# A change to a kernel

A Trainium2 kernel in raw Bass. Each change is traced through the code before it is run; then its result is given, and at the end why.

## The inputs

From the reference program:

~~~python
D_MODEL = 1024
BATCH = 1
SEQ = 2048
DEPTH = 1
DEC_BATCH = 1
DEC_SEQ = 32
PAST_LEN = 128
CHUNK = 64
QBLK = 128
MIX_WIDTH = D_MODEL
MLA_HEADS = 8
MLA_NOPE = 64
MLA_ROPE = 32
MLA_V = 64
Q_LORA = 384
KV_LORA = 256
ROPE_BASE = 10000.0
MLA_OUT = MLA_HEADS * MLA_V
MLA_IN = Q_LORA + KV_LORA + MLA_ROPE
MLA_SCALE = (MLA_NOPE + MLA_ROPE) ** -0.5
RWKV_HEADS = 8
RWKV_N = 64
RWKV_DIM = RWKV_HEADS * RWKV_N
DECAY_LORA = 64
AAA_LORA = 64
GATE_LORA = 128
RWKV_IN = 3 * RWKV_DIM + DECAY_LORA + AAA_LORA + GATE_LORA
IN_WIDTH = MLA_IN + RWKV_IN
N_GROUPS = 4
EXPERTS_PER_GROUP = 8
N_EXPERTS = N_GROUPS * EXPERTS_PER_GROUP
TOP_K = 2
D_EXPERT = 256
MOE_BLK = 256
LN_EPS = 1e-5
RMS_EPS = 1e-6
GN_EPS = 64e-5
NEG_INF = -1e30
DN_ALPHA = (2 * DEPTH) ** 0.25
DN_BETA = (8 * DEPTH) ** -0.25
kernel_name = "hybrid_mla_rwkv7_hmoe_stream_step"
F32 = jnp.float32
~~~

The reference program's inputs, by name, type and shape:

~~~text
x_prompt: float32 [1, 2048, 1024]
x_sample: float32 [1, 32, 1024]
cache_ckv: float32 [1, 1, 128, 256]
cache_kpe: float32 [1, 1, 128, 32]
state_wkv: float32 [1, 1, 8, 64, 64]
state_shift: float32 [1, 1, 1792]
w_in: float32 [1, 1024, 2464]
q_norm_g: float32 [1, 384]
kv_norm_g: float32 [1, 256]
w_uq: float32 [1, 384, 8, 96]
w_ukv: float32 [1, 256, 8, 128]
mu_shift: float32 [1, 1792]
w0: float32 [1, 512]
w2: float32 [1, 64, 512]
a0: float32 [1, 512]
a2: float32 [1, 64, 512]
g2: float32 [1, 128, 512]
k_k: float32 [1, 512]
k_a: float32 [1, 512]
r_k: float32 [1, 8, 64]
lnx_g: float32 [1, 512]
lnx_b: float32 [1, 512]
w_o: float32 [1, 1024, 1024]
ln1_g: float32 [1, 1024]
ln1_b: float32 [1, 1024]
w_gr: float32 [1, 1024, 4]
b_gr: float32 [1, 4]
w_er: float32 [1, 1024, 32]
b_er: float32 [1, 32]
w_eg: float32 [1, 32, 1024, 256]
w_eu: float32 [1, 32, 1024, 256]
w_ed: float32 [1, 32, 256, 1024]
ln2_g: float32 [1, 1024]
ln2_b: float32 [1, 1024]
~~~

## The kernel

This version passes the check below. Parts that the changes do not touch are left out, as marked.

~~~python
from contextlib import ExitStack
import numpy as np
import concourse.bass as bass
from concourse import mybir
F32 = mybir.dt.float32
I32 = mybir.dt.int32
ALU = mybir.AluOpType
ACT = mybir.ActivationFunctionType
AX = mybir.AxisListType
P = 128
D = 1024
SEQ, DEC, PAST = 2048, 32, 128
NT = SEQ // P + 1
TOK = NT * P
H = 8
# ... lines 16 to 23 left out
NG, EPG, FE = 4, 8, 256
NE = NG * EPG
NR = NG + NE
ASSIGN = 2 * (SEQ + DEC)
NBLK = (ASSIGN + NE * (P - 1)) // P
SLOTS = 4
# ... lines 30 to 118 left out
class Steps:
    def __init__(self, nc, ctx, name, names=None):
        self.sem = ctx.enter_context(nc.semaphore(name))
# ... lines 122 to 127 left out
    def whole(self):
        assert self.seen == self.per, (self.name, self.seen, self.per)
        self.seen = 0
    def done(self, turn, name):
        return self.per * (turn + 1) + self.names.index(name) + 1
class Dmas:
    def __init__(self, nc, ctx, name, n, start=0):
        self.sem = ctx.enter_context(nc.semaphore(name))
# ... lines 136 to 155 left out
    def do(self, ins, name):
        self.own.mark(ins, name)
        self.eng.wait_ge(self.own.sem, self.own.done(self.i, name))
# ... lines 159 to 177 left out
def woven(eng, count, a_steps, b_steps, front, back, order):
# ... lines 179 to 193 left out
    with eng.Fori(0, count - 1) as i:
        gens, turns = {}, []
# ... lines 196 to 205 left out
def layered(eng, count, stages, order):
    for _, _, steps, _ in stages:
# ... lines 208 to 210 left out
    def once(i):
        gens, turns = {}, []
# ... lines 213 to 232 left out
def bc(ap, n):
    return ap.unsqueeze(2).to_broadcast([ap.shape[0], ap.shape[1], n])
def bm(ap, n):
    return ap.unsqueeze(1).to_broadcast([ap.shape[0], n, ap.shape[1]])
def mixer(nc, io, scr):
    with ExitStack() as ctx:
        def sb(name, shape, dt=F32):
            return ctx.enter_context(nc.sbuf_tensor("mx_" + name, shape, dt))
# ... lines 241 to 248 left out
        ident = sb("ident", [P, P])
        cst = sb("cst", [P, 7, 64])
# ... lines 251 to 262 left out
        keep, shift0 = first[:, 0:1], first[:, 1:]
# ... lines 264 to 298 left out
        L, T = (sb(name, [P, 8, 64]) for name in "LT")
# ... lines 300 to 311 left out
        ones = sb("ones", [P, P])
# ... lines 313 to 316 left out
        ten, vec, act, pol = B["tensor"], B["vector"], B["scalar"], B["gpsimd"]
        oten, ovec, oact = (Steps(nc, ctx, "heads_" + n) for n in ("tensor", "vector", "scalar"))
        consts = Dmas(nc, ctx, "mx_consts", 13)
        w_part = [ctx.enter_context(nc.semaphore(f"mx_w_part{k}")) for k in range(5)]
        setup = ctx.enter_context(nc.semaphore("mx_setup"))
        passed = ctx.enter_context(nc.semaphore("mx_passed"))
        first_x, first_xT = (ctx.enter_context(nc.semaphore("mx_first_" + n)) for n in ("x", "xT"))
        biases = ctx.enter_context(nc.semaphore("mx_biases"))
        selected = ctx.enter_context(nc.semaphore("mx_selected"))
# ... lines 326 to 332 left out
        block = ctx.enter_context(nc.Block())
# ... lines 334 to 418 left out
        def _(g):
            for buf, val in ((cum, 0.0), (pr, 0.0), (S, 0.0), (ones, 1.0)):
                g.memset(buf[:], val).then_inc(setup, 1)
            g.wait_ge(setup, 4)
            g.wait_ge(consts.sem, consts.done(0))
            g.tensor_tensor(sel[:, 0:32], ident[:, 0:32], ident[:, 32:64], ALU.add).then_inc(selected, 1)
            for k in (2, 3):
                g.wait_ge(selected, k - 1)
                g.tensor_tensor(sel[:, 0:32], sel[:, 0:32], ident[:, 32 * k:32 * k + 32], ALU.add).then_inc(selected, 1)
            g.wait_ge(selected, 3)
            g.tensor_copy(sel[:, 32:48], sel[:, 16:32]).then_inc(selected, 1)
            g.tensor_copy(sel[:, 48:64], sel[:, 0:16]).then_inc(selected, 1)
            def rwkv(t):
                t.w(act, "exp_pos")
                t.w(vec, "u_r")
                t.w0(ten, "y1")
                t.do(g.tensor_tensor(AR[:, :, :, 1, :], halves(u[:, 0:4, :]), ep[:, :, :, 1:65], ALU.mult), "r_hat")
                t.w(vec, "kk_normed")
                t.do(g.tensor_tensor(t1[:], u[:, 0:4, :], kh[:], ALU.mult), "rk")
                t.do(g.tensor_tensor(t1[:], t1[:], bc(rkc, P), ALU.mult), "rkr")
                t.w(vec, "BB1")
                t.do(g.tensor_tensor(U, U, bm(one64[:], 8), ALU.add), "U_start")
                yield
            layered(g, NT, (("b", 1, pol, rwkv),), "")
        @block.scalar
        def _(a):
            a.wait_ge(consts.sem, consts.done(0))
# ... lines 446 to 574 left out
        def _(pe):
            pe.wait_ge(consts.sem, consts.done(0))
# ... lines 577 to 657 left out
            blocks = [(4 * c + q, q, slice(64 * c, 64 * c + 64), hs) for c in range(2) for q, _, hs in heads]
# ... lines 659 to 818 left out
        def _(v):
            v.wait_ge(consts.sem, consts.done(0))
# ... lines 821 to 858 left out
            def rwkv(t):
# ... lines 860 to 921 left out
                def pair(b):
# ... lines 923 to 983 left out
def attention(nc, io, scr):
# ... lines 985 to 990 left out
    def groups(j):
# ... lines 992 to 996 left out
    place = {c: n for n, c in enumerate(chunks)}
# ... lines 998 to 1001 left out
    def ends(n):
        return n == count - 1 or chunks[n + 1][:2] != chunks[n][:2]
    pairs = [(j, g, s) for j in range(NT) for g in range(len(groups(j))) for s in range(groups(j)[g][1])]
# ... lines 1005 to 1049 left out
    with ExitStack() as ctx:
        def sb(name, shape, dt=F32):
            return ctx.enter_context(nc.sbuf_tensor("at_" + name, shape, dt))
        bank = [ctx.enter_context(nc.psum_tensor(f"at_bank{b}", [P, 512], F32)) for b in range(8)]
        ident = sb("ident", [P, P])
# ... lines 1055 to 1065 left out
        ones = sb("ones", [P, 64])
# ... lines 1067 to 1072 left out
        ten, vec, act, pol = (Steps(nc, ctx, "attention_" + n, names) for n, names in (
            ("tensor", ten_names), ("vector", vec_names), ("scalar", act_names), ("gpsimd", pol_names)))
        latents = Dmas(nc, ctx, "at_latents", 10)
        setup = ctx.enter_context(nc.semaphore("at_setup"))
# ... lines 1077 to 1079 left out
        block = ctx.enter_context(nc.Block())
        turns = H // 2
# ... lines 1082 to 1084 left out
        @block.sync
        def _(sp):
            n = SEQ
            lt = scr["ckvT"].rearrange("(c p) n -> p c n", p=P)
# ... lines 1089 to 1091 left out
            for h, r in ((0, slice(NOPE, QK)), (1, slice(32, 64))):
                sp.dma_start(kT[h][r, 0:n], scr["kpeT"][:, 0:n]).then_inc(latents.sem, 16)
                sp.dma_start(kT[h][r, n:n + P], io["past_kpeT"]).then_inc(latents.sem, 16)
                sp.dma_start(kT[h][r, n + P:n + 2 * P], scr["kpeT"][:, n:n + P]).then_inc(latents.sem, 16)
            sp.dma_start(ident[:], io["ident"]).then_inc(latents.sem, 16)
            sp.sem_inc(o_out.sem, 16)
            last_scores = f"S{count - 1}"
            def loads(t, woven_in):
                t.ahead((ten, "V4", -1), (ten, last_scores, -1))
                i = t.i if isinstance(t.i, int) else sp.snap(t.i)
                heads = [bass.ds(2 * t.i + h if isinstance(t.i, int) else sp.snap(t.i * 2 + h), 1) for h in range(2)]
                yield
                t.w0(ten, "V4")
                for h, one in enumerate(heads):
# ... lines 1106 to 1109 left out
                q0, q1 = (scr["qT"][x].rearrange("a d n -> d (a n)") for x in heads)
# ... lines 1111 to 1113 left out
            def stores(t, woven_in):
                t.ahead((vec, last_out, 0))
                rows = bass.ds(t.i * P if isinstance(t.i, int) else sp.snap(t.i * P), P)
                yield
                t.w(vec, last_out)
                o_out.go(sp.dma_start(attnT[rows, :], o_sb[:].rearrange("p a n -> p (a n)")))
            woven(sp, turns, None, None, loads, stores, "abab")
            sp.wait_ge(o_out.sem, o_out.done(turns - 1))
        @block.gpsimd
        def _(g):
            g.memset(sums[:], 0.0).then_inc(setup, 1)
            g.memset(mx[:], -3e38).then_inc(setup, 1)
            g.memset(zero[:], 0.0).then_inc(setup, 1)
            g.memset(ones[:], 1.0).then_inc(setup, 1)
            g.memset(kT[1][0:32, :], 0.0).then_inc(setup, 1)
            g.memset(qT[1][0:32, :], 0.0).then_inc(setup, 1)
            g.wait_ge(setup, 6)
            def turn(t):
                for n in range(count):
                    wd, corner = width(n)
                    if corner:
                        if n >= NP:
                            t.w(ten, f"PT{n - NP}")
                        else:
                            t.w0(ten, f"PT{last_use[n]}")
                        t.mark(g.tensor_tensor(PQ[0:64, n % NP, wd - 64:wd], zero[0:64, :], zero[0:64, :], ALU.add), f"corner{n}")
            engine_loop(g, pol, turns, turn)
        @block.scalar
        def _(a):
# ... lines 1143 to 1174 left out
            engine_loop(a, act, turns, turn)
        @block.tensor
        def _(pe):
            pe.wait_ge(latents.sem, latents.done(0))
            pe.wait_ge(setup, 6)
            def scores(t, n):
                j, h, gi = chunks[n]
                k0 = groups(j)[gi][0]
# ... lines 1183 to 1187 left out
            def transposes(t, n):
# ... lines 1189 to 1194 left out
                for c in range(0, wd, P):
                    rows = min(P, wd - c)
                    ins = pe.transpose(bank[SB + n % TB][0:rows, c:c + P], PQ[:, n % NP, c:c + rows], ident[:, :])
                t.mark(ins, f"PT{n}")
            def values(t):
                for j in range(NT):
                    gs = groups(j)
                    for gi, (k0, k, last) in enumerate(gs):
                        m0, m1 = place[j, 0, gi], place[j, 1, gi]
# ... lines 1204 to 1209 left out
                        for s in range(k):
                            rows = last if s == k - 1 else P
                            end = gi == len(gs) - 1 and s == k - 1
                            for h, m in ((0, m0), (1, m1)):
                                ins = pe.matmul(bank[7][64 * h:64 * h + 64, 0:P], vals[0:rows, k0 + s, 64 * h:64 * h + 64],
                                                PT[0:rows, m % NPT, s, :], start=(gi == 0 and s == 0), stop=end)
# ... lines 1216 to 1218 left out
            def row_rec(t, j):
                t.w(vec, f"rec_wide{j}_1")
                t.mark(pe.transpose(bank[7][:, P:2 * P], wide[:].rearrange("p a n -> p (a n)"), ident[:, :]), f"recT{j}")
# ... lines 1222 to 1257 left out
            engine_loop(pe, ten, turns, turn)
        @block.vector
        def _(v):
            v.wait_ge(setup, 6)
            def maxima(t, n):
# ... lines 1263 to 1266 left out
                if corner:
                    v.tensor_reduce(mx[64:P, 0:1], b[64:P, wd - 64:wd], AX.X, ALU.max)
                    wd -= 64
                elif j == NT - 1:
                    v.tensor_reduce(mx[64:P, 0:1], b[64:P, 0:64], AX.X, ALU.max)
                t.do(v.tensor_reduce(mx[:, 1 + gi:2 + gi], b[:, 0:wd], AX.X, ALU.max), f"max{n}")
                if ends(n):
                    one = nm[:, j, h:h + 1]
                    t.do(v.tensor_reduce(one, mx[:, 0:2 + gi], AX.X, ALU.max, negate=True), f"rowmax{j}_{h}")
                    t.mark(v.tensor_scalar(nms[:, j, h:h + 1], one, SCALE, None, ALU.mult), f"negmax{j}_{h}")
            def row_sum(t, n):
                j, h, gi = chunks[n]
                t.w(act, f"exp{n}")
                t.do(v.tensor_reduce(total[:], sums[:, j, h, 0:2 + gi], AX.X, ALU.add), f"sum{j}_{h}")
# ... lines 1281 to 1286 left out
                t.mark(v.tensor_scalar(wide[:, h, :], ones[:], rec[:, 0:1], None, ALU.mult), f"rec_wide{j}_{h}")
# ... lines 1288 to 1292 left out
            def turn(t):
# ... lines 1294 to 1300 left out
                for n in range(steps + 1):
                    if n + AHEAD < count:
                        maxima(t, n + AHEAD)
                    if sum_names(n):
                        row_sum(t, n - LAG + 1)
                    if n - 1 in row_end:
                        output(t, row_end[n - 1])
                    if n < count:
                        t.w(ten, f"PT{n}")
                        if n >= NPT:
                            j, _, g = chunks[n - NPT]
                            t.w(ten, f"PV{j}_{g}")
                        wd, _ = width(n)
                        full, rest = wd // P, wd % P
                        b = bank[SB + n % TB]
                        ins = v.tensor_copy(PT[:, n % NPT, 0:full, :], b[:, 0:full * P].rearrange("p (a n) -> p a n", a=full))
                        if rest:
                            ins = v.tensor_copy(PT[0:rest, n % NPT, full, :], b[0:rest, full * P:(full + 1) * P])
# ... lines 1319 to 1325 stand in the diff
    with ExitStack() as ctx:
        def sb(name, shape, dt=F32):
            return ctx.enter_context(nc.sbuf_tensor("ro_" + name, shape, dt))
        bank = [ctx.enter_context(nc.psum_tensor(f"ro_bank{b}", [P, 512], F32)) for b in range(8)]
        b4 = [b[:, :].rearrange("p (a n) -> p a n", a=4) for b in bank]
        w_o = sb("w_o", [P, KC, D])
        w_r = sb("w_r", [P, KC, NR])
        rows = sb("rows", [P, 2, D])
        small = sb("small", [P, NR + NG + EPG])
        bias, prio4, prio8 = small[:, 0:NR], small[:, NR:NR + NG], small[:, NR + NG:]
        ident = sb("ident", [P, P])
        eps = sb("eps", [P, 1])
        vcol = sb("vcol", [P, NT])
        mix_a = sb("mix_a", [P, 4, P])
        mix_r = sb("mix_r", [P, 4, P])
        x = sb("x", [P, D])
        r = sb("r", [P, D])
        n = sb("n", [P, D])
        h = sb("h", [P, D])
        ha = sb("ha", [P, D])
        blank = sb("blank", [P, D])
# ... lines 1347 to 1353 left out
        ing = sb("ing", [P, NT, NE])
# ... lines 1355 to 1359 left out
        chosen = ctx.enter_context(nc.semaphore("ro_chosen"))
        exps = ctx.enter_context(nc.semaphore("ro_exps"))
        consts = Dmas(nc, ctx, "ro_consts", 7)
# ... lines 1363 to 1368 left out
        blanked = ctx.enter_context(nc.semaphore("ro_blanked"))
        block = ctx.enter_context(nc.Block())
        @block.sync
        def _(sp):
            for dst, src, k in ((w_o, io["w_o"], KC), (w_r, io["w_r"], KC)):
                sp.dma_start(dst[:], src.rearrange("p (a n) -> p a n", a=k)).then_inc(consts.sem, 16)
            sp.dma_start(rows[:], io["ln1"].rearrange("(o a) n -> o a n", o=1).to_broadcast([P, 2, D])).then_inc(consts.sem, 16)
            sp.dma_start(small[:], io["small"].to_broadcast([P, NR + NG + EPG])).then_inc(consts.sem, 16)
            sp.dma_start(ident[:], io["ident"]).then_inc(consts.sem, 16)
            sp.dma_start(eps[:], io["eps"]).then_inc(consts.sem, 16)
            sp.dma_start(vcol[:], io["vcol"]).then_inc(consts.sem, 16)
# ... lines 1380 to 1382 left out
            for name in ("hx", "acc"):
                blank_out.go(sp.dma_start(scr[name][TOK:TOK + P, :], blank[:]))
            def tile(t):
                static = isinstance(t.i, int)
                return (bass.ds(t.i * P if static else sp.snap(t.i * P), P), bass.ds(t.i if static else sp.snap(t.i), 1))
            def proj(t, woven_in):
# ... lines 1389 to 1392 left out
                mix_in.go(sp.dma_start(mix_r[:], scr["rwT"].rearrange("(c p) n -> p c n", p=P)[:, :, col]))
# ... lines 1394 to 1397 left out
            def route(t, woven_in):
# ... lines 1399 to 1402 left out
                h_out.go(sp.dma_start(scr["hx"][col, :], h[:]))
                t.w(bact, "scaled")
                acc_out.go(sp.dma_start(scr["acc"][col, :], ha[:]))
# ... lines 1406 to 1409 left out
        @block.gpsimd
        def _(g):
            g.memset(blank[:], 0.0).then_inc(blanked, 1)
            g.wait_ge(consts.sem, consts.done(0))
            def proj(t, woven_in):
                t.w(avec, "gain")
                t.w0(bten, "h_T1")
                t.w0(bact, "scaled")
                t.left(h_out)
                t.mark(g.tensor_tensor(h[:], n[:], rows[:, 1, :], ALU.add), "h")
                yield
            woven(g, NT, apol, None, proj, None, "")
        @block.scalar
        def _(a):
            a.wait_ge(consts.sem, consts.done(0))
            def proj(t, woven_in):
                yield
                t.w(avec, "stats")
                t.mark(a.activation(rstd[:], mv[:, 1:2], ACT.Sqrt, bias=eps[:, 0:1]), "root")
                t.w(avec, "shift")
                t.w0(apol, "h")
                t.mark(a.activation(n[:], r[:], ACT.Identity, bias=nmr[:, 0:1], scale=rstd[:, 0:1]), "normed")
            def route(t, woven_in):
                t.w(apol, "h")
                t.left(acc_out)
                t.mark(a.activation(ha[:], h[:], ACT.Copy, scale=ALPHA), "scaled")
                for k in range(2):
                    t.w(bten, f"h_T{k}")
                    t.mark(a.activation(hT[:, 4 * k:4 * k + 4, :], b4[3 + k], ACT.Copy), f"h_T{k}")
                yield
            woven(a, NT, aact, bact, proj, route, "aba")
            a.wait_ge(chosen, 2)
            a.activation(eg[:], eg[:], ACT.Exp).then_inc(exps, 1)
            a.wait_ge(chosen, ROUTE_GAP)
            a.activation(one[:, 4, :], one[:, 3, :], ACT.Exp).then_inc(exps, 1)
        @block.tensor
        def _(pe):
            pe.wait_ge(consts.sem, consts.done(0))
            def half(b, mix, k0, start):
                for k in range(4):
                    ins = pe.matmul(bank[1 + b][:, :], mix[:, k, :], w_o[:, k0 + k, b * 512:(b + 1) * 512],
                                    start=(start and k == 0), stop=(not start and k == 3))
                return ins
            def proj(t, woven_in):
                t.arrived(mix_in)
                t.w0(avec, "residual")
                half(0, mix_r, 4, True)
                t.mark(half(1, mix_r, 4, True), "first_half")
                t.arrived(at_in)
                half(0, mix_a, 0, False)
                yield
                t.mark(half(1, mix_a, 0, False), "out_proj")
                yield
            def route(t, woven_in):
                t.w(apol, "h")
                for k in range(2):
                    for c in range(4):
                        ins = pe.transpose(b4[3 + k][:, c, :], h[:, (4 * k + c) * P:(4 * k + c + 1) * P], ident[:, :])
                    t.mark(ins, f"h_T{k}")
                yield
                t.w(bact, "h_T1")
                t.w0(bvec, "logits")
                for k in range(KC):
                    ins = pe.matmul(bank[5][:, 0:NR], hT[:, k, :], w_r[:, k, :], start=(k == 0), stop=(k == KC - 1))
                t.mark(ins, "logits")
            woven(pe, NT, aten, bten, proj, route, "abab")
        @block.vector
        def _(v):
            v.wait_ge(consts.sem, consts.done(0))
            def proj(t, woven_in):
# ... lines 1480 to 1497 left out
                do(v.tensor_tensor(n[:], n[:], rows[:, 0, :], ALU.mult), "gain")
                yield
            def route(t, woven_in):
                t.w(bten, "logits")
                t.mark(v.tensor_tensor(lgs[:, bass.ds(t.i * NR, NR)], bank[5][:, 0:NR], bias, ALU.add), "logits")
# ... lines 1503 to 1506 left out
            def do(ins):
                count[0] += 1
                ins.then_inc(chosen, 1)
                v.wait_ge(chosen, count[0])
# ... lines 1511 to 1513 left out
            groups, experts_ = lg[:, :, 0:NG], lg[:, :, NG:NR]
            top, first, prob, gap, egap, share = (one[:, k, :] for k in range(6))
            do(v.tensor_reduce(top, groups, AX.X, ALU.max))
            tt(eg[:], groups, bc(top, NG), ALU.subtract)
            tt(ohg[:], groups, bc(top, NG), ALU.is_equal)
            tt(ohg[:], ohg[:], bm(prio4, NT), ALU.mult)
            do(v.tensor_reduce(first, ohg[:], AX.X, ALU.max))
            tt(ohg[:], ohg[:], bc(first, NG), ALU.is_equal)
            v.wait_ge(exps, 1)
            do(v.tensor_reduce(prob, eg[:], AX.X, ALU.add))
# ... lines 1524 to 1526 left out
            do(v.tensor_reduce(ein[:], ing[:].rearrange("p t (g e) -> p t e g", g=NG), AX.X, ALU.add))
            for k, (src, dst) in enumerate(((ein, o1), (e2, o2))):
                m = one[:, 6 + k, :]
                do(v.tensor_reduce(m, src[:], AX.X, ALU.max))
                tt(pr8[:], src[:], bc(m, EPG), ALU.is_equal)
                tt(pr8[:], pr8[:], bm(prio8, NT), ALU.mult)
                do(v.tensor_reduce(first, pr8[:], AX.X, ALU.max))
                tt(dst[:], pr8[:], bc(first, EPG), ALU.is_equal)
                if k == 0:
                    do(v.scalar_tensor_tensor(out=e2[:], in0=o1[:], scalar=-1e30, in1=ein[:], op0=ALU.mult, op1=ALU.add))
            tt(gap, one[:, 7, :], one[:, 6, :], ALU.subtract)
            assert count[0] == ROUTE_GAP, count[0]
            v.wait_ge(exps, 2)
            do(v.tensor_scalar(share, egap, 1.0, None, ALU.add))
            do(v.reciprocal(share, share))
            tt(share, share, prob, ALU.mult)
            do(v.tensor_copy(gate[:, 0:NT], share))
            tt(gate[:, NT:2 * NT], egap, share, ALU.mult)
            tt(ohg[:], ohg[:], bc(vcol[:, :], NG), ALU.mult)
            for k, o in enumerate((o1, o2)):
                out = oh[:, k * NT * NE:(k + 1) * NT * NE]
                tt(out.rearrange("p (t g e) -> p t g e", g=NG, e=EPG),
                   ohg[:].unsqueeze(3).to_broadcast([P, NT, NG, EPG]),
# ... lines 1550 to 1564 stand in the diff
        ident = cst[:, 0, :]
# ... lines 1566 to 1625 stand in the diff
            def do(ins):
# ... lines 1627 to 1643 stand in the diff
                do(v.tensor_tensor(base[:, t + 1, :], base[:, t, :], c, ALU.add))
            b = pb[0][:, 0:SPLIT].rearrange("p (t e) -> p t e", e=NE)
            do(v.tensor_tensor(ranks[:, 0:NT - 1, :], base[:, 0:NT - 1, :], b, ALU.add))
            do(v.tensor_tensor(ranks[:, NT - 1, :], base[:, NT - 1, :], pb[1][:, 0:NE], ALU.add))
# ... lines 1648 to 1654 stand in the diff
            for s in range(2):
                o = oh[:, s * NT * NE:(s + 1) * NT * NE].rearrange("p (t e) -> p t e", e=NE)
                do(v.tensor_tensor(tmp[:], o, ranks[:], ALU.mult))
# ... lines 1658 to 1681 stand in the diff
            return ctx.enter_context(nc.sbuf_tensor("ex_" + name, shape, dt))
        FC = FE // P
        bank = [ctx.enter_context(nc.psum_tensor(f"ex_bank{b}", [P, 512], F32)) for b in range(8)]
        b4 = [b[:, :].rearrange("p (a n) -> p a n", a=4) for b in bank]
        ident = sb("ident", [P, P])
        nought = sb("nought", [P, 1])
        spare = [sb(f"spare{s}", [P, 1]) for s in range(2)]
        spare_y = [sb(f"spare_y{s}", [P, 1]) for s in range(2)]
        dest = [sb(f"dest{s}", [P, 1], I32) for s in range(2)]
        gcol = [sb(f"gcol{s}", [P, 1]) for s in range(2)]
        started = ctx.enter_context(nc.semaphore("ex_started"))
        wg, wu, wd = sb("wg", [P, SLOTS, KC * FE]), sb("wu", [P, SLOTS, KC * FE]), sb("wd", [P, SLOTS, FC * D])
        idx, x, xT, th, hid, hT, y = ([sb(f"{n}{s}", shape, dt) for s in range(2)] for n, shape, dt in (
            ("idx", [P, 1], I32), ("x", [P, D], F32), ("xT", [P, KC, P], F32), ("th", [P, FE], F32),
            ("hid", [P, FE], F32), ("hT", [P, FC, P], F32), ("y", [P, D], F32)))
        A = {n: Steps(nc, ctx, "up_" + n) for n in ("tensor", "vector", "scalar", "gpsimd")}
        B = {n: Steps(nc, ctx, "down_" + n) for n in ("tensor", "scalar", "gpsimd")}
        aten, avec, aact, apol = A["tensor"], A["vector"], A["scalar"], A["gpsimd"]
        bten, bact, bpol = B["tensor"], B["scalar"], B["gpsimd"]
        const = Dmas(nc, ctx, "ex_const", 1)
        w_in = [Dmas(nc, ctx, f"ex_w_in{s}", 3, 1) for s in range(SLOTS)]
        ready = ctx.enter_context(nc.semaphore("ex_weights_ready"))
        x_in = [Dmas(nc, ctx, f"ex_x_in{s}", 1) for s in range(2)]
        y_add = [Dmas(nc, ctx, f"ex_y_add{s}", 1) for s in range(2)]
        block = ctx.enter_context(nc.Block())
        turns = NBLK // 2
        @block.sync
        def _(sp):
            sp.dma_start(ident[:], io["ident"]).then_inc(const.sem, 16)
            for s in range(SLOTS):
                sp.sem_inc(w_in[s].sem, 16 * 3)
            def turn(t):
                ends = [sp.value_load(keep["free_at"][0:1, bass.ds(t.i * SLOTS + s, 1)], min_val=0,
                                      max_val=NBLK) for s in range(SLOTS)]
                free_at = [sp.snap(e * (bten.per // 2) + bten.per) for e in ends]
                es = [bass.ds(sp.snap(t.i * SLOTS + s), 1) for s in range(SLOTS)]
                t.ahead(*[(w_in[(s - 2) % SLOTS], None, -1 if s < 2 else 0) for s in range(SLOTS)])
                for s, e in enumerate(es):
                    t._wait(w_in[(s - 2) % SLOTS], None, -1 if s < 2 else 0)
                    sp.sem_inc(ready, 1)
                    sp.wait_ge(bten.sem, free_at[s])
                    for dst, src, k in ((wg, io["w_eg"], KC), (wu, io["w_eu"], KC), (wd, io["w_ed"], FC)):
                        w_in[s].go(sp.dma_start(dst[:, s, :], src[e].rearrange("a (p k) n -> (a p) (k n)", k=k)))
            engine_loop(sp, None, NE // SLOTS, turn)
            for s in range(SLOTS - 2, SLOTS):
                sp.wait_ge(w_in[s].sem, w_in[s].done(NE // SLOTS - 1))
                sp.sem_inc(ready, 1)
        @block.gpsimd
        def _(g):
# ... lines 1731 to 1734 left out
            def gathers(t):
                for s in range(2):
                    t.w0(aten, f"x_T{s}1")
                    t.do(g.tensor_copy(idx[s][:], keep["tokens"][:, bass.ds(t.i * 2 + s, 1)]), f"idx{s}")
                    g.tensor_tensor(spare[s][:], nought[:], nought[:], ALU.add)
                    x_in[s].go(g.indirect_dma_start(x[s][:], None, scr["hx"],
                                                    bass.IndirectOffsetOnAxis(ap=idx[s][:, 0:1], axis=0)))
            def gates(t):
                for s in range(2):
                    t.w0(bact, f"y{s}")
                    t.mark(g.tensor_copy(gcol[s][:], keep["onehot"][:, bass.ds(t.i * 2 + s, 1)]), f"gate{s}")
            def add(t, s):
# ... lines 1747 to 1750 left out
                t.do(g.tensor_copy(dest[s][:], keep["tokens"][:, bass.ds(t.i * 2 + s, 1)]), f"dest{s}")
                t.w(bact, f"y{s}")
                g.tensor_tensor(spare_y[s][:], nought[:], nought[:], ALU.add)
                y_add[s].go(g.indirect_dma_start(scr["acc"], bass.IndirectOffsetOnAxis(ap=dest[s][:, 0:1], axis=0),
                                                 y[s][:], None, compute_op=ALU.add))
            def turn(i, more):
# ... lines 1757 to 1759 left out
                if more:
                    up = Turn(g, apol, i + 2)
                    gathers(up)
                    apol.whole()
                add(down, 1)
                bpol.whole()
            for i in range(2):
                gathers(Turn(g, apol, i))
                apol.whole()
            turn(0, True)
            with g.Fori(1, turns - 2) as i:
                turn(i, True)
            for i in range(turns - 2, turns):
                turn(i, False)
            for s in range(2):
                g.wait_ge(y_add[s].sem, y_add[s].done(turns - 1))
        @block.scalar
        def _(a):
            def up(t, woven_in):
                for s in range(2):
                    for k in range(2):
                        t.w(aten, f"x_T{s}{k}")
                        t.mark(a.activation(xT[s][:, 4 * k:4 * k + 4, :], b4[2 * s + k], ACT.Copy), f"x_T{s}{k}")
                yield
                for s in range(2):
                    t.w(aten, f"gate{s}")
                    t.w0(avec, f"hidden{s}")
                    t.mark(a.activation(th[s][:], bank[4][:, 0:FE], ACT.Tanh, scale=0.5), f"tanh{s}")
                    yield
            def down(t, woven_in):
                for s in range(2):
                    t.w(bten, f"h_T{s}")
                    t.mark(a.activation(hT[s][:], b4[2][:, 0:FC, :], ACT.Copy), f"h_T{s}")
                    yield
                    t.w(bten, f"down{s}")
                    if s == 0:
                        t.w(bpol, "gate0")
                        t.w0(bpol, "dest1")
                    else:
                        t.w(bpol, "dest0")
                    a.activation(y[s][:, 0:512], bank[6][:, :], ACT.Copy, scale=gcol[s][:, 0:1])
                    t.mark(a.activation(y[s][:, 512:D], bank[7][:, :], ACT.Copy, scale=gcol[s][:, 0:1]), f"y{s}")
                    yield
            woven(a, turns, aact, bact, up, down, "bababba")
        @block.tensor
        def _(pe):
            pe.wait_ge(const.sem, 16)
            def value(name, t, s, top):
                return pe.value_load(keep[name][0:1, bass.ds(t.i * 2 + s, 1)], min_val=0, max_val=top)
            def up(t, woven_in):
                experts_ready = [pe.snap(value("block_expert", t, s, NE - 1) + 3) for s in range(2)]
                slots = [bass.ds(value("slot", t, s, SLOTS - 1), 1) for s in range(2)]
                yield
                for s in range(2):
# ... lines 1814 to 1819 left out
                    for k in range(2):
                        for c in range(4):
                            ins = pe.transpose(b4[2 * s + k][:, c, :], xv[:, 4 * k + c, :], ident[:, :])
                        t.mark(ins, f"x_T{s}{k}")
                yield
                for s in range(2):
                    pe.wait_ge(ready, experts_ready[s])
                    t.w(aact, f"x_T{s}1")
                    for n, (w, name, read) in enumerate(((wg, "gate", "silu"), (wu, "up", "hidden"))):
# ... lines 1829 to 1835 left out
            def down(t, woven_in):
                slots = [bass.ds(value("slot", t, s, SLOTS - 1), 1) for s in range(2)]
                yield
                for s in range(2):
# ... lines 1840 to 1842 left out
                    for m in range(FC):
                        ins = pe.transpose(b4[2][:, m, :], hid[s][:, m:FE:FC], ident[:, :])
# ... lines 1845 to 1848 left out
                    for n in range(2):
                        for m in range(FC):
                            ins = pe.matmul(bank[6 + n][:, :], hT[s][:, m, :], wv[:, m * D + n * 512:m * D + (n + 1) * 512],
# ... lines 1852 to 1854 left out
            woven(pe, turns, aten, bten, up, down, "abbabababaa")
        @block.vector
        def _(v):
            def up(t, woven_in):
                for s in range(2):
                    t.w(aact, f"tanh{s}")
                    t.do(v.scalar_tensor_tensor(out=th[s][:], in0=th[s][:], scalar=1.0, in1=bank[4][:, 0:FE],
                                                op0=ALU.add, op1=ALU.mult), f"silu{s}")
                    t.w(aten, f"up{s}")
                    t.w0(bten, f"h_T{s}")
                    t.mark(v.scalar_tensor_tensor(out=hid[s][:], in0=th[s][:], scalar=0.5, in1=bank[5][:, 0:FE],
                                                  op0=ALU.mult, op1=ALU.mult), f"hidden{s}")
                yield
            woven(v, turns, avec, None, up, None, "")
def combine(nc, io, scr, keep):
    NB = 4
    with ExitStack() as ctx:
        def sb(name, shape, dt=F32):
            return ctx.enter_context(nc.sbuf_tensor("co_" + name, shape, dt))
        rows = sb("rows", [P, 2, D])
        eps = sb("eps", [P, 1])
        r, o = ([sb(f"{name}{k}", [P, D]) for k in range(NB)] for name in ("r", "o"))
# ... lines 1877 to 1879 left out
        rows_in = ctx.enter_context(nc.semaphore("co_rows_in"))
        eps_in = ctx.enter_context(nc.semaphore("co_eps_in"))
        r_in = [ctx.enter_context(nc.semaphore(f"co_r_in{k}")) for k in range(NB)]
        o_out = [ctx.enter_context(nc.semaphore(f"co_o_out{k}")) for k in range(NB)]
        halves, stats, rooted, inverted, centred, gained, done = (
            ctx.enter_context(nc.semaphore("co_" + name)) for name in
            ("halves", "stats", "rooted", "inverted", "centred", "gained", "done"))
        block = ctx.enter_context(nc.Block())
# ... lines 1888 to 1890 left out
        @block.sync
        def _(sp):
            sp.dma_start(eps[:], io["eps"]).then_inc(eps_in, 16)
            for t in range(NT):
                k = t % NB
                if t >= NB:
                    sp.wait_ge(gained, t - NB + 1)
                sp.dma_start(r[k][:], scr["acc"][t * P:(t + 1) * P, :]).then_inc(r_in[k], 16)
        @block.vector
        def _(v):
# ... lines 1901 to 1910 left out
            def apply(t):
# ... lines 1912 to 1915 left out
                v.scalar_tensor_tensor(out=o[k][:], in0=r[k][:], scalar=nmean[k][:, 0:1], in1=rows[:, 0, :], op0=ALU.add,
# ... lines 1917 to 1921 left out
                v.scalar_tensor_tensor(out=o[k][:], in0=o[k][:], scalar=rstd[k][:, 0:1], in1=rows[:, 1, :], op0=ALU.mult,
# ... lines 1923 to 1930 left out
        def _(a):
            ln2 = io["ln2"].rearrange("(o a) n -> o a n", o=1).to_broadcast([P, 2, D])
            a.dma_start(rows[:], ln2).then_inc(rows_in, 16)
            a.wait_ge(eps_in, 16)
            for t in range(NT):
                k = t % NB
                a.wait_ge(stats, t + 1)
                if t >= NB:
                    a.wait_ge(done, t - NB + 1)
                a.activation(rstd[k][:], mv[k][:, 1:2], ACT.Sqrt, bias=eps[:, 0:1]).then_inc(rooted, 1)
                if t >= 1:
                    store(a, t - 1)
            store(a, NT - 1)
            for k in range(NB):
                a.wait_ge(o_out[k], 16 * len(range(k, NT, NB)))
def _shape_constants():
# ... lines 1947 to 1951 left out
    cst = np.stack([head, head / 64.0, k < t, k <= t, k > t, off(1), off(1).T], 1).astype(f).reshape(P, 7 * P)
# ... lines 1953 to 1962 left out
    both = np.stack([np.concatenate([cos, cos], -1), np.concatenate([-sin, sin], -1)], 2)
# ... lines 1964 to 1967 left out
    return dict(cst=cst, levs=levs, rmsw=rms, rope=rope, ident=np.eye(P, dtype=f)), valid
def _by_channel(v):
    return np.moveaxis(v.reshape(v.shape[:-1] + (v.shape[-1] // P, P)), -1, 0)
def _layout(a):
# ... lines 1972 to 1974 left out
    def rows(m):
# ... lines 1976 to 2000 left out
    keep = np.ones((NT, P, 1), f)
# ... lines 2002 to 2019 left out
    before = (np.arange(P)[:, None] < np.arange(P)[None, :]).astype(f)
# ... lines 2021 to 2025 left out
    tok = np.arange(TOK).reshape(NT, P).T
# ... lines 2027 to 2032 left out
def program(nc, io, scr):
    mixer(nc, io, scr)
    attention(nc, io, scr)
    with ExitStack() as ctx:
        def kept(name, cols, dt=F32):
            return ctx.enter_context(nc.sbuf_tensor("kept_" + name, [P, cols], dt))
        keep = dict(onehot=kept("onehot", 2 * NT * NE), gate=kept("gate", 2 * NT), logits=kept("logits", NT * NR),
                    rows=kept("rows", 2 * NT, I32), tokens=kept("tokens", NBLK, I32),
                    block_expert=kept("block_expert", NBLK, I32),
                    slot=kept("slot", NBLK, I32), free_at=kept("free_at", SLOTS + NE, I32))
# ... lines 2043 to 2046 left out
_SCRATCH = dict(kpeT=(ROPE, TOK), ckvT=(KVL, TOK), qT=(H, QK, TOK), rwT=(512, TOK), attn=(TOK, 512), h=(TOK, D),
                table=((NBLK + 2) * P, 1), ys=(NBLK * P, D))
_OUTS = dict(y_out=(TOK, D), ckv_out=(NT, P, KVL), kpe_out=(NT, P, ROPE), edge_out=(NT, P, 2 * NPR),
             state_out=(NT, P, 256))
_SCRATCH_KIND = "Internal"
# ... lines 2052 to 2059 left out
def kernel(**inputs):
# ... lines 2061 to 2063 left out
    io, arrays = {}, {}
    for name, a in _layout(inputs).items():
        arrays["in_" + name] = np.ascontiguousarray(a)
        io[name] = nc.dram_tensor("in_" + name, a.shape, mybir.dt.from_np(a.dtype), kind="ExternalInput").ap()
    for name, shape in _OUTS.items():
        io[name] = nc.dram_tensor("out_" + name, shape, F32, kind="ExternalOutput").ap()
    scr = {name: nc.dram_tensor("scr_" + name, shape, F32, kind=_SCRATCH_KIND).ap() for name, shape in _SCRATCH.items()}
    program(nc, io, scr)
    return _outputs(_run(nc, [arrays], core_ids=[0]).results[0])
~~~

## The check

Each version is built for the chip and then run in the instruction-level simulator with its race detector on. The run must end, and the outputs must be finite and agree with the reference within bounds. A version can fail by a data race, a semaphore race, a deadlock, NaN or inf, wrong values, a read of memory that it has not written, or a refusal by the build. The simulator fills memory that was never written with NaN and refuses most reads of bytes that still belong to an earlier tile.

## Change 1, to the kernel above

~~~diff
--- before.py
+++ after.py
@@ -1319,7 +1319,7 @@
                         t.mark(ins, f"PT{n}")
             engine_loop(v, vec, turns, turn)
 def router(nc, io, scr, keep):
-    for name, shape in (("acc", (TOK + P, D)), ("hx", (TOK + P, D)), ("pairs", ((NBLK + 2) * P, 2))):
+    for name, shape in (("acc", (TOK + P, D)), ("hx", (TOK + P, D))):
         scr[name] = nc.dram_tensor("scr_" + name, shape, F32, kind=_SCRATCH_KIND).ap()
     attnT = transposed_out(scr)
     oh, gate, lgs = keep["onehot"], keep["gate"], keep["logits"]
@@ -1550,15 +1550,17 @@
                    o[:].unsqueeze(2).to_broadcast([P, NT, NG, EPG]), ALU.mult)
 def dispatch(nc, io, scr, keep):
     oh = keep["onehot"]
-    table = scr["pairs"]
     row_gate = oh[:, 0:NBLK]
     with ExitStack() as ctx:
         def sb(name, shape, dt=F32):
             return ctx.enter_context(nc.sbuf_tensor("di_" + name, shape, dt))
         KB = SEQ // P + 1
-        ps = ctx.enter_context(nc.psum_tensor("di_ps", [P, 512], F32))
+        NA = 2 * NT
         SPLIT = (NT - 1) * NE
+        PARTS = ((0, 9), (9, 18), (18, 26), (26, NA))
         pb = [ctx.enter_context(nc.psum_tensor(f"di_pb{b}", [P, 512], F32)) for b in range(4)]
+        rows = ctx.enter_context(nc.psum_tensor("di_rows", [P, 512], F32))
+        turned = ctx.enter_context(nc.psum_tensor("di_turned", [P, 512], F32))
         nums = sb("nums", [P, KB + NBLK])
         cols = sb("cols", [P, 3, NT])
         cst = sb("cst", [P, 3, P])
@@ -1566,60 +1568,54 @@
         both = sb("both", [P, NT * NE])
         base = sb("base", [P, NT + 1, NE])
         ranks = sb("ranks", [P, NT, NE])
-        ones = sb("ones", [P, NE])
+        ones = sb("ones", [P, P])
+        up = sb("up", [P, P])
         cmp1 = sb("cmp1", [P, NE, KB])
-        cmp2 = sb("cmp2", [P, NBLK, NE])
+        past = sb("past", [P, NE])
         blocks = sb("blocks", [P, NE])
         ends = sb("ends", [P, NE])
         starts = sb("starts", [P, NE])
-        be, be4 = sb("be", [P, NBLK]), sb("be4", [P, NBLK])
+        bcol = sb("bcol", [P, 2, 32])
         tmp = sb("tmp", [P, NT, NE])
         dest = sb("dest", [P, 2, NT])
-        desti = sb("desti", [P, 2 * NT], I32)
-        blank = sb("blank", [NBLK + 2, P, 2])
-        row_ones = sb("row_ones", [NBLK + 2, P])
-        pair = sb("pair", [P, 2 * NT, 2])
-        tok = sb("tok", [NBLK, P, 2])
+        which, within = sb("which", [P, NA]), sb("within", [P, NA])
+        token = sb("token", [P, NA])
+        at_row = sb("at_row", [P, NA, P])
+        at_block = sb("at_block", [P, NA, NBLK])
+        pair = sb("pair", [P, NA, 2, NBLK])
         vec = ctx.enter_context(nc.semaphore("di_vec"))
         consts = ctx.enter_context(nc.semaphore("di_consts"))
-        cleared = ctx.enter_context(nc.semaphore("di_cleared"))
-        scattered = ctx.enter_context(nc.semaphore("di_scattered"))
-        tok_in = ctx.enter_context(nc.semaphore("di_tok_in"))
+        summed = ctx.enter_context(nc.semaphore("di_summed"))
         counted = ctx.enter_context(nc.semaphore("di_counted"))
-        turned = ctx.enter_context(nc.semaphore("di_turned"))
-        BLANKS, SUMMED = 3, 5
-        DEST = NT + 23
+        marked = ctx.enter_context(nc.semaphore("di_marked"))
+        placed = ctx.enter_context(nc.semaphore("di_placed"))
+        columns = ctx.enter_context(nc.semaphore("di_columns"))
+        turns = ctx.enter_context(nc.semaphore("di_turns"))
         block = ctx.enter_context(nc.Block())
         @block.sync
         def _(sp):
+            sp.dma_start(cst[:], io["cst3"].rearrange("p (a n) -> p a n", a=3)).then_inc(consts, 16)
             sp.dma_start(nums[:], io["nums"].to_broadcast([P, KB + NBLK])).then_inc(consts, 16)
             sp.dma_start(cols[:], io["cols"].rearrange("p (a n) -> p a n", a=3)).then_inc(consts, 16)
-            sp.dma_start(cst[:], io["cst3"].rearrange("p (a n) -> p a n", a=3)).then_inc(consts, 16)
-            sp.wait_ge(vec, BLANKS)
-            sp.dma_start(table.rearrange("(b p) o -> b p o", p=P), blank[:]).then_inc(cleared, 16)
-            sp.wait_ge(scattered, 16 * 2 * NT)
-            sp.dma_start(tok[:], table[0:NBLK * P].rearrange("(b p) o -> b p o", p=P)).then_inc(tok_in, 16)
-            sp.wait_ge(tok_in, 16)
-        @block.gpsimd
-        def _(g):
-            g.wait_ge(cleared, 16)
-            g.wait_ge(vec, DEST)
-            for n in range(2 * NT):
-                g.indirect_dma_start(table, bass.IndirectOffsetOnAxis(ap=desti[:, n:n + 1], axis=0),
-                                     pair[:, n, :], None).then_inc(scattered, 16)
-            g.wait_ge(scattered, 16 * 2 * NT)
+            sp.wait_ge(consts, 48)
         @block.tensor
         def _(pe):
             pe.wait_ge(consts, 48)
-            pe.wait_ge(vec, SUMMED)
+            pe.wait_ge(summed, 1)
             for k in range(2):
                 pe.matmul(pb[2 * k][:, 0:SPLIT], cst[:, 1 + k, :], both[:, 0:SPLIT], start=True, stop=True)
                 ins = pe.matmul(pb[2 * k + 1][:, 0:NE], cst[:, 1 + k, :], both[:, SPLIT:], start=True, stop=True)
             ins.then_inc(counted, 1)
-            pe.wait_ge(tok_in, 16)
+            for k, (n0, n1) in enumerate(PARTS):
+                pe.wait_ge(marked, k + 1)
+                for n in range(n0, n1):
+                    ins = pe.matmul(rows[:, 0:2 * NBLK], at_row[:, n, :], pair[:, n].rearrange("p a n -> p (a n)"),
+                                    start=(n == 0), stop=(n == NA - 1))
+            ins.then_inc(placed, 1)
+            pe.wait_ge(columns, 1)
             for k in range(2):
-                ins = pe.transpose(ps[:, k * NBLK:(k + 1) * NBLK], tok[:, :, k], ident[0:NBLK, 0:NBLK])
-            ins.then_inc(turned, 1)
+                ins = pe.matmul(turned[0:32, k * P:k * P + P], bcol[:, k, :], ident, start=True, stop=True)
+            ins.then_inc(turns, 1)
         @block.vector
         def _(v):
             n = [0]
@@ -1627,17 +1623,12 @@
                 n[0] += 1
                 ins.then_inc(vec, 1)
                 v.wait_ge(vec, n[0])
-            do(v.memset(row_ones[:], 1.0))
-            do(v.memset(blank[:], 0.0))
-            do(v.tensor_tensor_scan(blank[:, :, 0], row_ones[:], row_ones[:], float(TOK - 1), ALU.mult, ALU.add))
-            assert n[0] == BLANKS, n[0]
+            v.tensor_tensor(both[:], oh[:, 0:NT * NE], oh[:, NT * NE:], ALU.add).then_inc(summed, 1)
             do(v.memset(ones[:], 1.0))
-            do(v.tensor_tensor(both[:], oh[:, 0:NT * NE], oh[:, NT * NE:], ALU.add))
-            assert n[0] == SUMMED, n[0]
+            do(v.memset(bcol[:], 0.0))
+            do(v.tensor_tensor_scan(up[:], ones[:], ones[:], -1.0, ALU.mult, ALU.add))
             do(v.memset(base[:, 0, :], 0.0))
             v.wait_ge(consts, 48)
-            do(v.tensor_copy(pair[:, :, 0].rearrange("p (s t) -> p s t", s=2), bm(cols[:, 0, :], 2)))
-            do(v.tensor_copy(pair[:, :, 1], keep["gate"][:]))
             v.wait_ge(counted, 1)
             for t in range(NT):
                 c = pb[2][:, t * NE:(t + 1) * NE] if t < NT - 1 else pb[3][:, 0:NE]
@@ -1648,7 +1639,7 @@
             counts = base[:, NT, :]
             do(v.tensor_tensor(cmp1[:], bc(counts, KB), bm(nums[:, 0:KB], NE), ALU.is_gt))
             do(v.tensor_reduce(blocks[:], cmp1[:], AX.X, ALU.add))
-            do(v.tensor_tensor_scan(ends[:], ones[:], blocks[:], 0.0, ALU.mult, ALU.add))
+            do(v.tensor_tensor_scan(ends[:], ones[:, 0:NE], blocks[:], 0.0, ALU.mult, ALU.add))
             do(v.tensor_tensor(starts[:], ends[:], blocks[:], ALU.subtract))
             do(v.tensor_scalar(starts[:], starts[:], float(P), None, ALU.mult))
             do(v.tensor_tensor(ranks[:], ranks[:], bm(starts[:], NT), ALU.add))
@@ -1658,24 +1649,38 @@
                 do(v.tensor_reduce(dest[:, s, :], tmp[:], AX.X, ALU.add))
             do(v.tensor_tensor(dest[:], dest[:], bm(cols[:, 1, :], 2), ALU.add))
             do(v.tensor_scalar(dest[:, 1, NT - 1:NT], dest[:, 1, NT - 1:NT], cols[:, 2, 0:1], None, ALU.add))
-            do(v.tensor_copy(desti[:], dest[:].rearrange("p a n -> p (a n)")))
-            assert n[0] == DEST, n[0]
-            do(v.tensor_tensor(cmp2[:], bm(ends[:], NBLK), bc(nums[:, KB:KB + NBLK], NE), ALU.is_le))
-            do(v.tensor_reduce(be[:], cmp2[:], AX.X, ALU.add))
-            do(v.tensor_scalar(be[:], be[:], float(NE - 1), None, ALU.min))
-            do(v.tensor_copy(keep["block_expert"][:], be[:]))
-            v.tensor_scalar(be4[:], be[:], float(P // SLOTS), None, ALU.mult)
+            def whole(out, x, by):
+                do(v.tensor_scalar(out, x, 1.0 / by, -0.5 + 0.5 / by, ALU.mult, ALU.add))
+                do(v.tensor_scalar(out, out, 1.5 * 2 ** 23, None, ALU.add))
+                do(v.tensor_scalar(out, out, -1.5 * 2 ** 23, None, ALU.add))
+            place = dest[:].rearrange("p s t -> p (s t)")
+            whole(which[:], place, P)
+            do(v.scalar_tensor_tensor(out=within[:], in0=which[:], scalar=-float(P), in1=place, op0=ALU.mult, op1=ALU.add))
+            do(v.scalar_tensor_tensor(out=token[:].rearrange("p (s t) -> p s t", s=2), in0=bm(cols[:, 0, :], 2),
+                                      scalar=-float(TOK), in1=within[:].rearrange("p (s t) -> p s t", s=2), op0=ALU.add,
+                                      op1=ALU.subtract))
+            gate = keep["gate"]
+            for n0, n1 in PARTS:
+                k = n1 - n0
+                v.tensor_tensor(at_row[:, n0:n1, :], bc(within[:, n0:n1], P), bm(up[:], k), ALU.is_equal)
+                do(v.tensor_tensor(at_block[:, n0:n1, :], bc(which[:, n0:n1], NBLK), bm(up[:, 0:NBLK], k), ALU.is_equal))
+                do(v.tensor_tensor(pair[:, n0:n1, 0, :], at_block[:, n0:n1, :], bc(token[:, n0:n1], NBLK), ALU.mult))
+                v.tensor_tensor(pair[:, n0:n1, 1, :], at_block[:, n0:n1, :], bc(gate[:, n0:n1], NBLK),
+                                ALU.mult).then_inc(marked, 1)
+            do(v.tensor_scalar(past[:], ends[:], cols[:, 0, 0:1], None, ALU.is_le))
+            do(v.tensor_reduce(bcol[:, 0, 0:1], past[:], AX.X, ALU.add))
+            do(v.tensor_scalar(bcol[:, 0, 0:1], bcol[:, 0, 0:1], float(NE - 1), None, ALU.min))
+            whole(bcol[:, 1, 0:1], bcol[:, 0, 0:1], SLOTS)
+            v.scalar_tensor_tensor(out=bcol[:, 1, 0:1], in0=bcol[:, 1, 0:1], scalar=-float(SLOTS), in1=bcol[:, 0, 0:1],
+                                   op0=ALU.mult, op1=ALU.add).then_inc(columns, 1)
+            v.tensor_copy(keep["free_at"][:, SLOTS:SLOTS + NE], ends[:])
             do(v.memset(keep["free_at"][:, 0:SLOTS], 0))
-            groups = NE // SLOTS - 1
-            do(v.tensor_tensor(cmp2[:, :, 0:groups], bc(be4[:], groups), bm(nums[:, 1:1 + groups], NBLK), ALU.is_ge))
-            do(v.tensor_reduce(be4[:], cmp2[:, :, 0:groups], AX.X, ALU.add))
-            do(v.scalar_tensor_tensor(out=be4[:], in0=be4[:], scalar=-float(SLOTS), in1=be[:], op0=ALU.mult,
-                                      op1=ALU.add))
-            do(v.tensor_copy(keep["slot"][:], be4[:]))
-            do(v.tensor_copy(keep["free_at"][:, SLOTS:SLOTS + NE], ends[:]))
-            v.wait_ge(turned, 1)
-            do(v.tensor_copy(keep["tokens"][:], ps[:, 0:NBLK]))
-            do(v.tensor_copy(row_gate, ps[:, NBLK:2 * NBLK]))
+            v.wait_ge(placed, 1)
+            v.tensor_scalar(keep["tokens"][:], rows[:, 0:NBLK], cols[:, 0, 0:1], float(TOK), ALU.add, ALU.add)
+            do(v.tensor_copy(row_gate, rows[:, NBLK:2 * NBLK]))
+            v.wait_ge(turns, 1)
+            v.tensor_copy(keep["block_expert"][0:1, :], turned[0:1, 0:NBLK])
+            do(v.tensor_copy(keep["slot"][0:1, :], turned[0:1, P:P + NBLK]))
 def experts(nc, io, scr, keep):
     with ExitStack() as ctx:
         def sb(name, shape, dt=F32):
~~~

### Trace

1. The hunks in order.
- `router`: the DRAM scratch `pairs` is dropped.
- `dispatch` allocation: `ps` is gone. PSUM is now `pb[0..3]`, `rows` and `turned`. New SBUF buffers are `up`, `past`, `bcol`, `which`, `within`, `token`, `at_row`, `at_block` and a larger `pair`. New semaphores are `summed`, `marked`, `placed`, `columns` and `turns`.
- Sync and gpsimd: three constant loads remain; the clear, scatter and reload are removed.
- Tensor: 34 accumulating matmuls into `rows`, then two into `turned`.
- Vector: a new start, the `whole` helper, one-hot building by parts, and new outputs to `tokens`, `onehot`, `block_expert`, `slot` and `free_at`.

2. Sizes. NT = 17 and NA = 34. ASSIGN = 2·2080 = 4160, so NBLK = (4160 + 32·127)//128 = 8224//128 = 64. `PARTS` covers 0–9, 9–18, 18–26 and 26–34, all 34 columns once. `rows` uses 2·64 = 128 fp32 columns and `turned` uses 256. Each fits one 2 KiB bank, and six banks of eight are taken. In SBUF, `at_row` is 17408 B, `at_block` 8704 B and `pair` 17408 B per partition. The other buffers are small and `cmp2` (8192 B) is gone, so space is no concern in this phase.

3. Does any removed block leave a wait behind? `cleared`, `scattered`, `tok_in` and the `DEST`, `BLANKS` and `SUMMED` thresholds disappear together with their waits. The sync engine waits for `consts` 48, which three loads of 16 give. All users of the constants also wait for the full 48, so a partial count decides nothing. No printed line outside `dispatch` reads `scr["pairs"]`; the lines left out of `program` cannot be judged.

4. Semaphore walk. Vector increments `summed` on the write of `both`; tensor waits `summed` 1, runs four matmuls and increments `counted` on the last. Vector waits `counted` 1 before reading `pb`. Vector then increments `marked` once per part; tensor waits 1, 2, 3, 4. After n = 33 it increments `placed`. Vector increments `columns` before it waits `placed`, so tensor's `columns` wait is satisfied. `turns` follows. There is no cycle. Each semaphore has one incrementing engine, so no foreign increment can meet a wait.

5. Start of the vector stream. `both` is written without a vector wait, but only tensor reads it in the printed lines, behind `summed`. The `ones` memset completes under `do` before the scan. The scan starts at -1.0 with state·1 + 1, giving 0, 1, …, 127 in `up`. The narrowed `ones[:, 0:NE]` matches the 32 columns of `ends` and `blocks`.

6. Is the rounding of `whole` right? For by = 128 and x = 128q + r, the first instruction gives q + r/128 - 0.49609375. For r = 0 this is q - 0.496; for r = 127 it is q + 0.496. Adding 1.5·2^23 puts the value where the fp32 step is 1, so it rounds to q; subtracting restores q. The three instructions write fp32 SBUF separately and each has its `do`. For by = 4 the offsets run from -0.375 to +0.375, also safe. Thus `within` = r and `slot` = expert mod 4, with expert 31 giving 31 - 28 = 3.

7. Token value. `token` = tok - TOK - within. At row p = within, the matmul sums one nonzero product, and the final `tensor_scalar` adds p and TOK, restoring tok. This takes `cols[:, 0, 0:1]` to be the partition number, consistent with the old copy of `cols[:, 0, :]` as tokens and `tok = np.arange(TOK).reshape(NT, P).T`, although the packing line is left out. An empty row gets 0 + p + TOK, exactly the old scan's blank entry. An empty gate is 0, as before. TOK + p stays inside the TOK + P rows of `hx` and `acc`.

8. Padding tokens. Their one-hot is zeroed by `vcol`, so `dest` comes only from `cols[:, 1]` plus `cols[:, 2]`. The old table had NBLK + 2 blocks and `tok` read only the first 64, so these should give `which` 64 or 65. `up[:, 0:NBLK]` ends at 63, hence `at_block` is zero for them. The lines that fill `cols` are unseen, but the old scatter needed the same dump region.
Could a non-finite gate of a padding row now poison a sum as NaN·0, where the scatter once isolated it? The gate is `share * prob` from exponentials of real logits; padding rows of `h` are also stored to `hx` and transposed in the tile with valid rows. Nothing printed makes them non-finite. This stays a small residual risk.

9. Orientation. `at_row[:, n, :]` is [token, row] as stationary and `pair[:, n]` is [token, 128] as moving, so the output is [row, block], what `keep["tokens"]` and `row_gate` need. Index n = s·17 + t agrees with `dest` viewed as (s t), with `token` and with `gate[:, NT:2*NT]`. Assigned slots are unique by rank, so no row and block sums two tokens.

10. Same-engine hazards. In each part `at_row` has no increment, but the later `do` and the `marked` instruction follow it on Vector, whose queue the Trainium skill's tensor page calls strict FIFO; its vector page says that one intervening op removes the stale read. `at_block` is waited on before both products. `pair[..., 0, :]` is waited on before `marked`, and `pair[..., 1, :]` carries it. For k = 0 tensor reads n = 0..8 while Vector writes 9..17, which is disjoint. No printed line overwrites these buffers.

11. PSUM. The `rows` group opens with `start` at n = 0 only and stays alone in its bank; the waits between parts do not touch it. The two `turned` matmuls both use `start` in one bank. By the PSUM page of the Trainium skill that clears written bits, not data, and neither group accumulates further, so columns 0–127 survive the second. Vector reads `rows` while tensor may write `turned`: separate banks. It reads `turned` only behind `turns`.

12. Block experts. `past` compares `ends` with p for p as the block number, and the sum over 32 experts is clamped to 31, as in the old code. `bcol` was cleared whole, so the matmul with `ident` reads written finite data. Output [32, 128] has row 0 equal to column 0 of `bcol`. The copies take 64 columns into partition 0. The printed consumers read `keep[name][0:1, ...]` only, so the missing partitions are not read there. The last `bcol` write carries `columns` and is preceded by waited steps.

13. Tail. The `free_at` copy of `ends` and its memset touch disjoint columns. `row_gate` overwrites `oh` columns 0–63 after all reads of `oh` have finished: `both` precedes `placed` through `summed`, and the `tmp` products were waited on. Reads from PSUM into int32 SBUF take one PSUM input each, which is legal. The two pointer scalars read SBUF written under `consts`.

14. Weighing. The riskiest new access is tensor's read of `at_row` and `pair` by parts; `.then_inc(marked, 1)` on the last write of each part, with `pe.wait_ge(marked, k + 1)`, closes it. What remains is the unseen packing of `cols` and the finiteness of padding gates. No fault follows from the printed lines, and the forecast is a pass.

Verdict before the run: it passes the check (chance of passing: 86 in 100).

### Result

The version passed the check. It also gave the right result on a Trainium2 chip.

## Why change 1 passed

A near version read memory that it had not written, or went out of bounds:

~~~text
RuntimeError: Attempt to read data for sbuf tensor ex_wg (id: 162) accessed memory that's potentially conflicting with
  - di_at_row (line 1556, 
~~~

From that version to this one:

~~~diff
--- before.py
+++ after.py
@@ -1630,6 +1630,4 @@
             do(v.memset(base[:, 0, :], 0.0))
             v.wait_ge(consts, 48)
-            do(v.tensor_scalar(token[:].rearrange("p (s t) -> p s t", s=2), bm(cols[:, 0, :], 2), -float(TOK - 1), None,
-                               ALU.add))
             v.wait_ge(counted, 1)
             for t in range(NT):
@@ -1654,9 +1652,12 @@
             def whole(out, x, by):
                 do(v.tensor_scalar(out, x, 1.0 / by, -0.5 + 0.5 / by, ALU.mult, ALU.add))
-                do(v.tensor_scalar(out, out, 2.0 ** 23, None, ALU.add))
-                do(v.tensor_scalar(out, out, -2.0 ** 23, None, ALU.add))
+                do(v.tensor_scalar(out, out, 1.5 * 2 ** 23, None, ALU.add))
+                do(v.tensor_scalar(out, out, -1.5 * 2 ** 23, None, ALU.add))
             place = dest[:].rearrange("p s t -> p (s t)")
             whole(which[:], place, P)
             do(v.scalar_tensor_tensor(out=within[:], in0=which[:], scalar=-float(P), in1=place, op0=ALU.mult, op1=ALU.add))
+            do(v.scalar_tensor_tensor(out=token[:].rearrange("p (s t) -> p s t", s=2), in0=bm(cols[:, 0, :], 2),
+                                      scalar=-float(TOK), in1=within[:].rearrange("p (s t) -> p s t", s=2), op0=ALU.add,
+                                      op1=ALU.subtract))
             gate = keep["gate"]
             for n0, n1 in PARTS:
@@ -1676,5 +1677,5 @@
             do(v.memset(keep["free_at"][:, 0:SLOTS], 0))
             v.wait_ge(placed, 1)
-            v.tensor_scalar(keep["tokens"][:], rows[:, 0:NBLK], float(TOK - 1), None, ALU.add)
+            v.tensor_scalar(keep["tokens"][:], rows[:, 0:NBLK], cols[:, 0, 0:1], float(TOK), ALU.add, ALU.add)
             do(v.tensor_copy(row_gate, rows[:, NBLK:2 * NBLK]))
             v.wait_ge(turns, 1)
~~~

The easiest place to break was `whole`, which rounds by adding a large constant. The code sets the rule, with fp32 spacing: the sum must land where the step is 1, even when the addend is negative. Under `-0.5 + 0.5 / by`, expert 0 with `by` = 4 gives -0.375. `1.5 * 2 ** 23` keeps the sum above 2^23, so it rounds to 0 and the slot is 0.

The near version added `2.0 ** 23`. The sum 2^23 - 0.375 falls below 2^23, where the step is 0.5, and becomes 2^23 - 0.5. The result is -0.5, and the `scalar=-float(SLOTS)` line gives slot 0 + 2 = 2. Tensor waits for `ready` at 0 + 3, which follows the load of slot 0 (`w_in[0]`), not slot 2. A `wg` read there finds bytes still owned by `at_row`, matching the message that `ex_wg` conflicts with `di_at_row`. The message names no slot, so this exact block is the likely pair.

The same fault would hit destinations 0 to 31: `which` becomes -0.5 and matches no block in `at_block`. The near run stopped on the slot read, so that effect is not run separately.

The trace in hindsight. Step 6 decided it: it carried the negative offsets, -0.496 and -0.375, through `1.5 * 2 ** 23` and found step 1. Recounted, both round to 0, and expert 31 gives 31 - 28 = 3. Step 14 ranked the `marked` handoff as riskiest, while the near run broke on the rounding that step 6 had closed. Step 7 on the packing of `cols`, and step 8 on `cols` sending padding to `which` 64 or 65 and on finite padding gates, rested on left-out lines. The pass settles these doubts for the tested input, and the chip run also gave the right result.

To carry over. When a change rounds in fp32 by adding and subtracting a constant, work the smallest input, including a negative offset, and check that the sum stays where the step is 1; then follow the rounded value into every index it forms.
